# A change to a kernel

A Trainium2 kernel in Tile. Each change is traced through the code before it is run; then its result is given, and at the end why.

## The inputs

From the reference program:

~~~python
D_MODEL = 1024
BATCH = 1
SEQ = 1024
DEPTH = 1
HEAD_DIM = 64
NA_HEADS = 8
NA_WIDTH = NA_HEADS * HEAD_DIM
NA_KH = 8
NA_KW = 16
GRID_W = 64
SWA_Q_HEADS = 8
SWA_KV_HEADS = 2
SWA_WIDTH = SWA_Q_HEADS * HEAD_DIM
SWA_KV_WIDTH = SWA_KV_HEADS * HEAD_DIM
SWA_WINDOW = 128
SWA_BLOCK = 128
ROPE_THETA = 10000.0
MIX_WIDTH = NA_WIDTH + SWA_WIDTH
LN_EPS = 1e-5
MASK_VALUE = -1e30
SECTION_WIDTHS = (NA_WIDTH, NA_WIDTH, NA_WIDTH, NA_WIDTH, SWA_WIDTH, SWA_KV_WIDTH, SWA_KV_WIDTH, SWA_WIDTH)
IN_WIDTH = sum(SECTION_WIDTHS)
SPLIT_POINTS = tuple(sum(SECTION_WIDTHS[:i + 1]) for i in range(len(SECTION_WIDTHS) - 1))
DEEPNORM_ALPHA = (2.0 * DEPTH) ** 0.25
DEEPNORM_BETA = (8.0 * DEPTH) ** -0.25
kernel_name = "hymba_natten_swa_deepnorm_encoder"
_drawn_inputs = setup_inputs
def setup_inputs(seed: int = 0) -> dict:
    key = jax.random.key(seed)
    k_x, k_in, k_rpb, k_sink, k_out, k_g, k_b = jax.random.split(key, 7)
    x = jax.random.normal(k_x, (BATCH, SEQ, D_MODEL), jnp.float32)
    col_scale = jnp.concatenate([
        jnp.ones((2 * NA_WIDTH,), jnp.float32),
        jnp.full((NA_WIDTH,), DEEPNORM_BETA, jnp.float32),
        jnp.ones((NA_WIDTH + SWA_WIDTH + SWA_KV_WIDTH,), jnp.float32),
        jnp.full((SWA_KV_WIDTH,), DEEPNORM_BETA, jnp.float32),
        jnp.ones((SWA_WIDTH,), jnp.float32),
    ])
    w_in = jax.random.normal(k_in, (DEPTH, D_MODEL, IN_WIDTH), jnp.float32) * (D_MODEL ** -0.5) * col_scale
    rel_pos_bias = 0.02 * jax.random.normal(k_rpb, (DEPTH, NA_HEADS, 2 * NA_KH - 1, 2 * NA_KW - 1), jnp.float32)
    sink_logits = 0.5 * jax.random.normal(k_sink, (DEPTH, SWA_Q_HEADS), jnp.float32)
    w_out = jax.random.normal(k_out, (DEPTH, MIX_WIDTH, D_MODEL), jnp.float32) * (MIX_WIDTH ** -0.5) * DEEPNORM_BETA
    ln_gain = 1.0 + 0.02 * jax.random.normal(k_g, (DEPTH, D_MODEL), jnp.float32)
    ln_bias = 0.02 * jax.random.normal(k_b, (DEPTH, D_MODEL), jnp.float32)
    return {"x": x, "w_in": w_in, "rel_pos_bias": rel_pos_bias, "sink_logits": sink_logits,
            "w_out": w_out, "ln_gain": ln_gain, "ln_bias": ln_bias}
def setup_inputs(seed=0):
    import zlib
    import numpy as np
    out = dict(_drawn_inputs(seed))
    spreads = {}
    factors = {'rel_pos_bias': 64.0, 'sink_logits': 64.0, 'ln_gain': 7.316, 'ln_bias': 7.415}
    for name, (base, spread) in spreads.items():
        noise = np.random.default_rng([zlib.crc32(name.encode()), seed]).standard_normal(out[name].shape)
        drawn = base * np.exp(spread * noise) if base else spread * noise
        out[name] = __import__('jax').numpy.asarray(drawn.astype(out[name].dtype))
    for name, factor in factors.items():
        out[name] = (out[name] * factor).astype(out[name].dtype)
    return out
~~~

## The kernel

This version passes the check below. Parts that the changes do not touch are left out, as marked.

~~~python
from contextlib import ExitStack
import concourse.bass as bass
import concourse.tile as tile
from concourse import mybir
from concourse.masks import make_identity
F32 = mybir.dt.float32
F32R = mybir.dt.float32r
F16 = mybir.dt.float16
I32 = mybir.dt.int32
BF16 = mybir.dt.bfloat16
AF = mybir.ActivationFunctionType
ALU = mybir.AluOpType
S = 1024
D = 1024
HD = 64
GW = 64
ROWS = 16
KT = D // 128
ALPHA = 2.0 ** 0.25
EPS = 1e-5
NEG = -1e30
PSCALE = 2.0 ** 14
MSCALE = 2.0 ** -44
QSCALE = 2.0 ** -15
LTT, LPP, BP, BH, BR, ND, NA, NX, F1 = 1, 6, 2, 9, 5, 1, 1, 6, 0.2
NSPLIT, NP = 6, 2
ORDER = ["zb0", "zb1", "zb2", "kb", "qb0", "zb3", "qb1", "z0", "qb2", "k0", "qb3", "z1", "q0", "k1", "q1",
         "k2", "q2", "z2", "k3", "q3", "z3"]
NPRO = 6
NS = 21 - NPRO
NR = 8
FILL = ORDER[NPRO:]
FILL_AT = [0, 8, 17, 25, 33, 41, 49, 57, 66, 74, 81, 89, 97, 105, 112, 121, 123.5, 126, 128, 131, 136]
ZTAG = {"z3": "zv", "z1": "zc", "z2": "zs", "zb2": "zd", "z0": "ze"}
KO = (2, 3, 4, 5, 6, 7, 0, 1)
X1_AT = ((0,), (1,), (2,), (3, 4), (5,), (6, 7), (), ())
Z3_END = 119
WIN_AT = [186, 202, 218, 234]
VA_AT = [46, 49, 52, 55]
VA_STEP = [(0, 1, 1), (0, 1, 3), (1, 0, 1), (1, 0, 3)]
WO_TAG = ("wor", "wor", "raw", "raw") + ("wr",) * 5 + ("wor", "wor", "raw", "raw", "raw", "wr", "wr")
WO_SCAN = ((9, 2), (12, 4), (10, 6), (13, 8), (14, 10), (15, 13))
WO_PREV = {15: ("s", 9), 0: ("s", 10), 1: ("s", 15), 2: ("s", 12), 3: ("s", 13), 11: ("s", 14)}
WO_SCALE = 55
M_AT = [26, 42, 57, 80]
POP2_AT = (105, 112)
WO_AT = [67, 71, 75, 79, 84, 88, 93, 98]
WO_LD = [16, 22, 19, 25, 36, 39, 42, 45, 48, 112, 116, 28, 130, 130, 130, 130]
WP = 256
WIN0 = (0, 8, 24, 40)
WINW = (24, 32, 32, 24)
NROW = (11, 12)
NKEY = tuple(12 * w for w in WINW)
BOFF = (0, 23 * WINW[0], 23 * WINW[0], 23 * (WINW[0] + WINW[1]))
BTOT = 23 * (WINW[0] + WINW[1] + WINW[3])
ROPE_PERM = list(range(0, 16)) + list(range(32, 48)) + list(range(16, 32)) + list(range(48, 64))
SWAP = list(range(16, 32)) + list(range(0, 16))
def hybrid_block(ctx, tc, xT, x, wt, wv, wo, bias, sink, gain, lbias, cos, sin, bmask, out):
    nc = tc.nc
    PS = bass.MemoryType.PSUM
    const = ctx.enter_context(tc.tile_pool(name="const", bufs=1))
    big = ctx.enter_context(tc.tile_pool(name="big", bufs=8))
    wp = ctx.enter_context(tc.tile_pool(name="wp", bufs=3))
    zp = ctx.enter_context(tc.tile_pool(name="zp", bufs=1))
    dram = ctx.enter_context(tc.tile_pool(name="dram", bufs=1, space=bass.MemoryType.DRAM))
    ps2 = ctx.enter_context(tc.tile_pool(name="ps2", bufs=2, space=PS))
    ps1 = ctx.enter_context(tc.tile_pool(name="ps1", bufs=1, space=PS))
    def bank(tag):
        bufs = {"pj": 2, "s": 4, "t": 2}[tag]
        return (ps1 if bufs == 1 else ps2).tile([128, 512], F32, tag=tag, name=f"ps_{tag}", bufs=bufs)
    vd = dram.tile([4, S, 256], F16, name="vd")
    vwin = [dram.tile([4, ROWS, WINW[b] * 256], F16, name=f"vwin{b}") for b in range(4)]
    taken = [0]
    def big_tile(name, shape=(128, 2, 512), dt=F32R):
        n = taken[0]
        taken[0] += 1
        tag = "big" if n < 8 or 16 <= n < 24 or n >= 32 + NS else "big2"
        return big.tile(list(shape), dt, tag=tag, name=name)
    xh, xl, x16h, x16l = {}, {}, {}, {}
    for half in range(2):
        for k in range(KT):
            t = big_tile(f"x{half}{k}", dt=F32 if half else F32R)
            xh[half, k], xl[half, k] = t[:, 0, :], t[:, 1, :]
    zt = {}
    def zslot(name, tag="z"):
        return zp.tile([128, S], F32, tag=tag, name=name, bufs=3 if tag == "z" else 1)
    identf = const.tile([128, 128], F32, name="identf")
    make_identity(nc, identf)
    vb = zp.tile([128, 8, 2, 2, HD], F16, tag="zv", name="vb", bufs=1)
    vsc = const.tile([128, 1], F32, name="vsc")
    vrs = const.tile([128, 1], F32, name="vrs")
    zc = const.tile([128, 3], F32, name="zc")
    zi = const.tile([128, 2], F32, name="zi")
    mc = const.tile([128, 1], F32, name="mc")
    wom = const.tile([128, 16], F32, name="wom")
    wog = const.tile([128, 1], F32, name="wog")
    wos = const.tile([128, 1], F32, name="wos")
    yc = const.tile([128, 1], F32, name="yc")
    invt = const.tile([128, 2], F32, name="invt")
    NT = len(ORDER)
    unit = const.tile([128, 2], F32, name="unit")
    runit = const.tile([128, 2], F32, name="runit")
    xrs, xsc, wvs = unit[:, 0:1], runit[:, 0:1], runit[:, 1:2]
    vdq = const.tile([128, 1], F32, name="vdq")
    NW = NPRO + 1
    wm = const.tile([128, 2 * NPRO + NS], F32, name="wm")
    wg = const.tile([128, NW], F32, name="wg")
    wsc = const.tile([128, NW], F32, name="wsc")
    inv = const.tile([128, NW], F32, name="inv")
    sg = const.tile([128, 3], F32, name="sg")
    rsg = const.tile([128, 1], F32, name="rsg")
    junk = zp.tile([128, 2048], BF16, tag="ze", name="junk", bufs=1)
    warm = const.tile([128, 128], F16, name="warm")
    nc.vector.memset(warm, 0.0)
    ones = const.tile([128, 128], BF16, name="ones")
    nc.vector.memset(ones, 2.0 ** -13)
    bm = const.tile([128, 384], F32, name="bm")
    sk = const.tile([128, 8], F32, name="sk")
    nsk = const.tile([128, 8], F32, name="nsk")
    raws, parts, tiles = {}, {}, {}
    def stk(kind):
        if kind == "q":
            return tiles["kq"].tile([128, S], F16, tag="qs", name="qs", bufs=4)
        return tiles["kq"].tile([128, S], F16, tag="ks", name="ks", bufs=8)
    ENG = ("act", "dve", "pool", "sp")
    queues = {e: [] for e in ENG}
    clock = {"step": None}
    class Op:
        def __init__(self, eng, fn, deps, prio):
            self.eng, self.fn, self.deps, self.step = eng, fn, [d for d in deps if d is not None], None
            self.prio, self.born, self.lag = prio, clock["step"], 2 if eng == "sp" else 0
        def emit(self):
            self.fn()
            self.step = -1 if clock["step"] is None else clock["step"]
    def enq(eng, fn, *deps, prio=1, after=0):
        op = Op(eng, fn, deps, prio)
        if clock["step"] is not None:
            queues[eng].append(op)
        elif after:
            events.setdefault(ran[0] + after, []).append(op.emit)
        else:
            op.emit()
        return op
    ran, events = [0], {}
    def pop(eng, n, top=1, same=False):
        q = queues[eng]
        ready = [op for op in q if op.prio <= top and all(
            d.step is not None and d.step + d.lag < clock["step"] + (same and op.prio == 0 and d.eng == "act") for d in op.deps)]
        for op in sorted(ready, key=lambda op: op.prio)[:n]:
            q.remove(op)
            op.emit()
    def need(*ops):
        for op in ops:
            if op.step is None:
                need(*op.deps)
                queues[op.eng].remove(op)
                op.emit()
    NH = 2 * len(ORDER)
    NL = NH - 2 * NR
    def w_load(m):
        if m < NL:
            raw = wp.tile([128, 4, 128], F32, tag="wr", name=f"wr{m}", bufs=5)
            nc.sync.dma_start(raw, wt[m // 2, m % 2])
            raws[m] = raw
    def w_split(m):
        if m >= NH:
            return
        def hi():
            h = wp.tile([128, 4, 128], F16, tag="wh", name=f"wh{m}", bufs=4)
            l = wp.tile([128, 4, 128], F16, tag="wl", name=f"wl{m}", bufs=4)
            parts[m] = (h, l)
            nc.scalar.activation(h, raws[m], AF.Copy, scale=scale)
        def lo():
            h, l = parts[m]
            raw = raws.pop(m)
            nc.gpsimd.tensor_scalar(raw, raw, scale, 1.0, op0=ALU.mult, op1=ALU.mult)
            nc.gpsimd.tensor_sub(l, raw, h)
        g = min(m // 2, NPRO)
        scale = wsc[:, g:g + 1]
# ... lines 180 to 185 left out
    def w_scan(m):
        nc.scalar.activation(junk[:, :512], raws[m].rearrange("p k c -> p (k c)"), AF.Abs, accum_out=wm[:, m:m + 1])
# ... lines 188 to 190 left out
        ps = bank("t")
# ... lines 192 to 213 left out
    def own(kind, p, j):
        if (kind, p, j) not in stks:
            stks[kind, p, j] = stk(kind)
        return stks[kind, p, j]
    def split_hl(h, l, src, scaled, eng):
        def hi():
            if scaled:
                nc.scalar.activation(h(), src, AF.Copy, scale=QSCALE)
            else:
                nc.scalar.copy(h(), src)
        def lo():
            if scaled:
                nc.vector.scalar_tensor_tensor(l(), src, QSCALE, h(), op0=ALU.mult, op1=ALU.subtract)
            else:
                (nc.gpsimd if eng == "pool" else nc.vector).tensor_sub(l(), src, h())
        return hi, lo
    def split_q(p, half, src, dep=None):
        sl = slice(512 * half, 512 * half + 512)
        ops = []
# ... lines 233 to 241 left out
        return ops
    def split_k(p, half, src, dep=None):
        sl = slice(512 * half, 512 * half + 512)
        ops = []
# ... lines 246 to 251 left out
            def dup_(w, j=j, a=a, o=o):
                t = own(w, p, j)
                nc.gpsimd.tensor_copy(t[o, sl], t[a, sl])
# ... lines 255 to 261 left out
    def rope(ps, half):
        live = clock["step"] is not None
        sl = slice(512 * half, 512 * half + 512)
        eng, mul = ("pool", nc.gpsimd) if live else ("dve", nc.vector)
        raw = tiles["ap"].tile([128, 512], F32, tag="va", name="rp_raw", bufs=6)
        sw = tiles["ap"].tile([128, 512], F32, tag="va", name="rp_sw", bufs=6)
        o1 = enq("act", lambda: nc.scalar.activation(raw, ps, AF.Copy, scale=QSCALE), prio=0)
        o2 = enq("dve", lambda: nc.vector.stream_shuffle(sw, raw, SWAP), o1, after=2)
        o3 = enq(eng, lambda: mul.tensor_mul(raw, raw, tiles["cos"][:, sl]), o2, after=3)
        o4 = enq(eng, lambda: mul.tensor_mul(sw, sw, tiles["sin"][:, sl]), o2, after=3)
        o5 = enq(eng, lambda: mul.tensor_add(raw, raw, sw), o3, o4, after=4)
        return raw, o1, o5
# ... lines 274 to 301 left out
    def z_col(e):
        i = 0 if e in (4, 5, 6) else 1 if e == 7 else 2
        return zc[:, i:i + 1]
    groups = []
    def new_group():
        if len(groups) >= 2:
            need(*groups[-2])
        return bank("pj")
# ... lines 310 to 364 left out
    def run_to(c):
        while ran[0] < c:
            pump(1)
            ran[0] += 1
            for fn in events.pop(ran[0], ()):
                fn()
    def pump(n):
        while n > 0 and fill:
            try:
                next(fill[0])
                n -= 1
            except StopIteration:
                fill.pop(0)
    ordered = ExitStack()
    with ExitStack() as vctx:
        vp = vctx.enter_context(tc.tile_pool(name="vp", bufs=2))
        vw = vctx.enter_context(tc.tile_pool(name="vw", bufs=1))
        wvh, wvl = [], []
        wvm = vw.tile([128, KT], F32, name="wvm")
        ps = bank("t")
        for _ in range(26):
            nc.tensor.matmul(ps[:, :128], warm, warm, start=True, stop=True)
        wraw, xraw, nst = {}, {}, [0]
        def wv_stage(k):
            nst[0] += 1
            return vp.tile([128, 640], F32, tag=("wvr", "vt")[(nst[0] - 1) // 3 % 2], name="wvraw", bufs=3)
        def load_x(half, k, cuts=(0, 512)):
            raw = xraw[k] = vp.tile([128, 512], F32, tag="xr", name="xraw", bufs=4)
            for a, b in zip(cuts, cuts[1:]):
                nc.sync.dma_start(raw[:, a:b], xT[half, k, :, a:b])
                yield
            for a, b in zip(cuts, cuts[1:]):
                (nc.scalar.copy if len(cuts) == 2 else nc.vector.tensor_copy)(xh[half, k][:, a:b], raw[:, a:b])
                yield
            for a, b in zip(cuts, cuts[1:]):
                nc.vector.tensor_sub(xl[half, k][:, a:b], raw[:, a:b], xh[half, k][:, a:b].bitcast(F32))
                yield
        def load_wv(k, cuts=(0, 640)):
            raw = wraw[k] = wv_stage(k)
            for a, b in zip(cuts, cuts[1:]):
                nc.sync.dma_start(raw[:, a:b], wv[k, :, a:b])
                yield
            h = vw.tile([128, 640], F32R, name=f"wvh{k}")
            l = vw.tile([128, 640], F32R, name=f"wvl{k}")
            wvh.append(h)
            wvl.append(l)
            for a, b in zip(cuts, cuts[1:]):
                nc.scalar.copy(h[:, a:b], raw[:, a:b])
                yield
            for a, b in zip(cuts, cuts[1:]):
                (nc.gpsimd if k >= 6 else nc.vector).tensor_sub(l[:, a:b], raw[:, a:b], h[:, a:b].bitcast(F32))
                yield
        def first_tiles():
            xr = vp.tile([128, 512], F32, tag="xr", name="xraw", bufs=4)
            wr = wv_stage(0)
            h = vw.tile([128, 640], F32R, name="wvh0")
            l = vw.tile([128, 640], F32R, name="wvl0")
            wvh.append(h)
            wvl.append(l)
            for a in (0, 256):
                if a == 0:
                    nc.sync.dma_start(wr[:, :320], wv[0, :, :320])
                nc.sync.dma_start(xr[:, a:a + 256], xT[0, 0, :, a:a + 256])
            nc.sync.dma_start(wr[:, 320:], wv[0, :, 320:])
            xa, xb = xh[0, 0], xl[0, 0]
            for a in range(2):
                xs, ws = slice(256 * a, 256 * a + 256), slice(320 * a, 320 * a + 320)
                nc.scalar.copy(h[:, ws], wr[:, ws])
                nc.vector.tensor_copy(xa[:, xs], xr[:, xs])
                nc.vector.tensor_sub(xb[:, xs], xr[:, xs], xa[:, xs].bitcast(F32))
                nc.vector.tensor_sub(l[:, ws], wr[:, ws], h[:, ws].bitcast(F32))
        def wv_sum(k):
            nc.scalar.activation(junk[:, :640], wvh[k].bitcast(F32), AF.Abs, accum_out=wvm[:, k:k + 1])
        def interleave(*gens):
            gens = list(gens)
            while gens:
                gens = [g for g in gens if next(g, g) is not g]
        def v_mms(ps, t, a, k, passes=(0, 1, 2)):
            ts = slice(128 * (t % 4), 128 * (t % 4) + 128)
            cs = slice(320 * a, 320 * a + 320)
            for i in passes:
                if t < 4:
                    lh, rh = ((xh[0, k], wvh[k]), (xl[0, k], wvh[k]), (xh[0, k], wvl[k]))[i]
                else:
                    (xa, xb), (wa, wb) = (x16h[1, k], x16l[1, k]), wv16[k]
                    lh, rh = ((xa, wa), (xb, wa), (xa, wb))[i]
                ko = KO if t >= 4 else range(KT)
                nc.tensor.matmul(ps[:, :320], lh[:, ts], rh[:, cs],
                                 start=(k == ko[0] and i == 0), stop=(k == ko[-1] and i == 2))
        AXX = mybir.AxisListType.X
        xm = const.tile([128, 16], F32, name="xm")
        def x_max(half, k):
            i = 8 * half + k
            nc.vector.tensor_reduce(xm[:, i:i + 1], xh[half, k] if half else xh[half, k].bitcast(F32), axis=AXX, op=ALU.max,
                                    apply_absolute_value=True)
        def x1_load(k):
            nc.sync.dma_start(xh[1, k], xT[1, k])
        least = vw.tile([32, 2], F32, name="least")
        nc.gpsimd.memset(least[:, 0:1], 2.0 ** -16)
        nc.gpsimd.memset(least[:, 1:2], 2.0 ** -30)
        def scales():
            g2 = vw.tile([128, 2], F32, name="g2")
            ta, tb = (vw.tile([128, 2, 32], F32, name=f"t{n}") for n in "ab")
            m4 = vw.tile([32, 2, 4], F32, name="m4")
# ... lines 469 to 480 left out
        wq = [zslot(f"wq{i}") for i in range(3)] + [zslot("wq3", "zc"), zslot("wq4", "zs"), zslot("wq5", "zd")]
        wq = [t.bitcast(F16)[:, 640 * i:640 * i + 640] for t in wq for i in range(3)]
        wv16 = [(wq[2 * k], wq[2 * k + 1]) for k in range(KT)]
        def wv_again(k):
            wraw[k] = wv_stage(k)
            nc.sync.dma_start(wraw[k], wv[k])
        def wv_hi(k):
            nc.scalar.activation(wv16[k][0], wraw[k], AF.Copy, scale=wvs)
        def wv_lo(k):
            h, l = wv16[k]
            nc.vector.scalar_tensor_tensor(l, wraw.pop(k), wvs, h, op0=ALU.mult, op1=ALU.subtract)
            if k in (2, 3):
                wv_again(k - 2)
        def x0_again(k):
            xraw[k] = vp.tile([128, 512], F32, tag="xr", name="xraw2", bufs=4)
            nc.sync.dma_start(xraw[k], xT[0, k])
        def x16_part(half, k):
            raw = xh[1, k] if half else xraw.pop(k)
            if (half, k) not in x16h:
                for j in (k // 2,) if half else (2, 3, 0, 1):
                    t = big_tile(f"xf{half}{2 * j}", (128, 2, 2, 512), F16)
                    for i in range(2):
                        x16h[half, 2 * j + i], x16l[half, 2 * j + i] = t[:, i, 0, :], t[:, i, 1, :]
            h, l = x16h[half, k], x16l[half, k]
            nc.scalar.activation(h, raw, AF.Copy, scale=xsc)
            nc.vector.scalar_tensor_tensor(l, raw, xsc, h, op0=ALU.mult, op1=ALU.subtract)
            if not half and k >= 4:
                x0_again(k - 4)
        v32 = [vw.tile([128, 640], F32, name=f"v32_{t}") for t in range(8)]
        vm = vw.tile([128, 8], F32, name="vm")
        def v_out(ps, t, a, eng="act"):
            cs = slice(320 * a, 320 * a + 320)
            if t >= 4:
                nc.scalar.activation(v32[t][:, cs], ps[:, :320], AF.Copy, scale=vdq)
            else:
                (nc.scalar.copy if eng == "act" else nc.vector.tensor_copy)(v32[t][:, cs], ps[:, :320])
        def v_max(t):
            nc.vector.tensor_reduce(vm[:, t:t + 1], v32[t], axis=AXX, op=ALU.max, apply_absolute_value=True)
        tags = ("pj", "pj", "s", "s", "t", "t", "s", "s")
        banks = [bank(t) for t in tags]
        ordered.enter_context(tc.manual_schedule())
        first_tiles()
        interleave(load_x(0, 1), load_wv(1))
        for k in range(KT):
            if k + 2 < KT:
                gens = load_x(0, k + 2), load_wv(k + 2)
                for i in range(2):
                    for g in gens:
                        next(g)
            for j in X1_AT[k]:
                x1_load(j)
            wv_sum(k)
# ... lines 533 to 538 left out
            for a in range(2):
                for ts in ((0, 1), (2, 3)) if k == 0 else ((0, 1, 2, 3),) if k < KT - 1 else ((0,), (1,), (3,), (2,)):
                    for ps in (0,), (1,), (2,):
                        for t in ts:
                            v_mms(banks[2 * t + a], t, a, k, ps)
        x_max(0, 7)
        x_max(1, 6)
        x_max(1, 7)
        scales()
        for m in range(5):
            w_load(m)
        nc.sync.dma_start(bm, bmask)
        nc.sync.dma_start(sk, sink)
        def ahead(i):
            if i < KT:
                k = KO[i]
                wv_hi(k)
                x16_part(1, k)
                wv_lo(k)
        wv_hi(KO[0])
        x16_part(1, KO[0])
        for i, eng in ((0, "act"), (2, "act"), (6, "dve"), (1, "dve"), (3, "act"), (7, "act")):
            v_out(banks[i], i // 2, i % 2, eng)
        wv_lo(KO[0])
        ahead(1)
        v_out(banks[4], 2, 0)
        ahead(2)
        v_out(banks[5], 2, 1)
        nc.vector.tensor_mul(vdq, unit[:, 0:1], unit[:, 1:2])
        part = {i: bank(tags[i]) for i in (0, 1, 2, 3, 6, 7)}
        for i, k in enumerate(KO):
            ahead(i + 3)
            if 1 <= i < 5:
                w_scan(i - 1)
            if i >= 3:
                x16_part(0, (i + 1) % KT)
            for ps in ((0,), (1,), (2,)) if i < 2 else ((0, 1, 2),):
                for a in range(2):
                    for t in (0, 1, 3):
                        v_mms(part[2 * t + a], 4 + t, a, k, ps)
            if i in (4, 6):
                w_scale(i // 2 - 2)
# ... lines 581 to 583 left out
        def sum_load(i):
            if i < NS:
                sums[i] = big_tile(f"ws{i}", (128, 2, 4, 128), F32)
                nc.sync.dma_start(sums[i], wt[NPRO + i].rearrange("h p k c -> p h k c"))
        for i in range(4):
            sum_load(i)
        for t in (0, 1, 3):
            for a in range(2):
                v_out(part[2 * t + a], 4 + t, a)
        nc.vector.tensor_scalar_mul(nsk, sk, -1.0)
        for a in range(2):
            ps = bank(tags[4 + a])
            for k in KO:
                v_mms(ps, 6, a, k)
# ... lines 598 to 608 left out
        v_max(6)
        def table_load(nm, src, tag):
            tiles[nm] = zslot(nm, tag)
            nc.sync.dma_start(tiles[nm], src)
        vg = vw.tile([128, 1], F32, name="vg")
        def v_scale():
            nc.vector.tensor_reduce(vg, vm, axis=AXX, op=ALU.max)
            ps = bank("s")
            nc.tensor.transpose(ps[:, :128], vg.to_broadcast([128, 128]), identf)
            nc.vector.tensor_reduce(vg, ps[:, :128], axis=AXX, op=ALU.max)
            nc.vector.tensor_scalar_max(vg, vg, 2.0 ** -100)
            nc.vector.tensor_scalar(vg.bitcast(I32), vg.bitcast(I32), 0x7F800000, None, op0=ALU.bitwise_and)
            nc.vector.tensor_scalar_mul(vsc, vg, 2.0 ** -14)
            nc.vector.reciprocal(vrs, vsc)
            nc.vector.tensor_scalar_mul(vsc, vsc, 1.0 / PSCALE)
        vts = {}
        def v_part(t):
            if t > 0:
                vt, v3 = vts.pop(t - 1)
                nc.vector.scalar_tensor_tensor(vt[:, :, 1, :], v3, vrs, vt[:, :, 0, :], op0=ALU.mult, op1=ALU.subtract)
                nc.vector.tensor_copy(vb[:, t - 1], vt[:, 8:10])
                nc.sync.dma_start(
                    vd[:, 128 * (t - 1):128 * t, :].rearrange("q p e -> p q e"),
                    vt[:, 0:8].rearrange("p (q h) i e -> p q (h i e)", h=2))
            if t < 8:
                vt = vp.tile([128, 10, 2, HD], F16, tag=("vt", "wvr")[t % 2], name=f"vt{t}", bufs=3)
                v3 = v32[t].rearrange("p (h e) -> p h e", e=HD)
                nc.scalar.activation(vt[:, :, 0, :], v3, AF.Copy, scale=vrs)
                vts[t] = vt, v3
        def sum_w(i):
            t, c = sums[i].rearrange("p h k c -> p (h k c)"), 2 * NPRO + i
            if i >= NS - NR:
                for h in range(2):
                    raws[2 * (NPRO + i) + h] = sums[i][:, h]
            if i not in (1, 4, 7):
                nc.scalar.activation(junk[:, :1024], t, AF.Abs, accum_out=wm[:, c:c + 1])
            else:
                nc.vector.tensor_reduce(wm[:, c:c + 1], t, axis=AXX, op=ALU.add, apply_absolute_value=True)
            sum_load(i + 4)
        def at(c, fn, *a):
            events.setdefault(c, []).append(lambda: fn(*a))
        at(16, v_scale)
        at(20, table_load, "cos", cos, "zc")
# ... lines 652 to 656 left out
        at(219, w_scale, NPRO)
        fill.extend(project(n) for n in ORDER[:NPRO])
        run_to(100)
    rawp = ctx.enter_context(tc.tile_pool(name="rawp", bufs=3, reuse_waits="tile"))
    actx = ExitStack()
    tiles["kq"] = actx.enter_context(tc.tile_pool(name="kq", bufs=4, reuse_waits="tile"))
    ap = actx.enter_context(tc.tile_pool(name="ap", bufs=3, reuse_waits="tile"))
    tiles["ap"] = ap
    va = {}
    def window(b):
        bulk["last"] = bulk["step"]
        nc.sync.dma_start(vwin[b], vd.rearrange("q (r c) e -> q r (c e)", c=GW)[
            :, :, 256 * WIN0[b]:256 * (WIN0[b] + WINW[b])])
    def gather_v(p, b):
        w = WINW[b]
        t = ap.tile([128, 4, 256], F16, tag="va", name=f"va{p}_{b}", bufs=6)
        bulk["last"] = bulk["step"]
        nc.sync.dma_start(t[:4 * w], vwin[b][p].rearrange("(g i) (c e) -> (i c) g e", g=4, e=256))
        va[p, b] = t
    def unit_list():
        us = []
        for p in range(4):
            for j in range(2):
                for i in range(8):
                    us.append(("b", p, j, i, i % 2 == 1))
        for p in range(4):
            for j in range(2):
                for b in range(4):
                    for half in range(2):
                        us.append(("a", p, j, (b, half), half == 1))
        return us
    units = unit_list()
    split = [ap.tile([128, 3, 2, 128], F16, name=f"split{i}", bufs=1) for i in range(NSPLIT)]
    sns = [ap.tile([128, 388], F32, name=f"sn{i}", bufs=1) for i in range(2)]
    for t in split:
        nc.gpsimd.memset(t, 0.0)
    LD = 7
    bulk = {"last": None, "step": None}
    st = {}
    on = {}
    def geom(u):
        g, p, j, t, _ = u
        if g == "a":
            b, half = t
            w = WINW[b]
            return NKEY[b], [4 * w] * 3
        lo, hi = max(t - 1, 0), min(t + 2, 8)
        return 128 * (hi - lo), [128] * (hi - lo)
    def stage_load(u, i):
        g, p, j, t, _ = u
        n, _c = geom(u)
        if g == "a":
            b, half = t
            if half == 0 and b != 2:
                bulk["last"] = clock["step"] + 1
                bt = ap.tile([128, 23 * WINW[1]], F32, tag="bs", name="bias", bufs=BR)
                o, m = BOFF[b], 23 * WINW[b]
                nc.sync.dma_start(bt[:, :m], bias[2 * p + j, :, o:o + m])
                bv = bt[:, :m]
                ld = Op("sp", None, [], 1)
                ld.step = i
                op = enq("pool", lambda: nc.gpsimd.tensor_scalar(bv, bv, rsg, -1.0, op0=ALU.mult, op1=ALU.mult),
                         ld, prio=0)
                st["bias"] = bt, op
            o = 11 * WINW[b] * half
            st[u, "b"] = st["bias"][0][:, o:o + NROW[half] * WINW[b]], st["bias"][1]
    def stage_qk(u):
        g, p, j, t, _ = u
        n, _c = geom(u)
        ps = bank("s")
        m, end = n, 384
        if g == "a":
            b, half = t
            m, end = NROW[half] * WINW[b], 384 if half else 384 - WINW[1]
            q = stks["q", p, j][:, 512 * half + 128 * b:512 * half + 128 * b + 128]
            sl = [stks[w, p, j].rearrange("p (r c) -> p r c", c=GW)[
                :, 4 * half:4 * half + NROW[half], WIN0[b]:WIN0[b] + WINW[b]] for w in ("kh", "kl")]
            bias_t, op = st.pop((u, "b"))
            need(op)
            init = 3e38
        else:
            q = stks["q", f"b{p}", j][:, 128 * t:128 * t + 128]
            lo = max(t - 1, 0) * 128
            kv = p // 2
            sl = [stks[w, "b", kv][:, lo:lo + n] for w in ("kh", "kl")]
            bias_t = bm[:, 128 if t == 0 else 0:(128 if t == 0 else 0) + n]
            h = 2 * p + j
            init = nsk[:, h:h + 1]
        nc.tensor.matmul(ps[:, :m], q, sl[0], start=True, stop=False)
        nc.tensor.matmul(ps[:, :m], q, sl[1], start=False, stop=True)
        s0 = sns[units.index(u) % 2]
        sn = s0[:, end - m:]
        if g == "b" and t < 2:
            nc.vector.tensor_copy(s0[:, 384:385], nsk[:, h:h + 1])
        elif units.index(u) == 64:
            nc.vector.memset(s0[:, 384 - WINW[1]:384], -NEG)
        nm = ap.tile([128, 1], F32, tag="nm", name="nm", bufs=6)
        c = min(p, 1) if g == "b" else 2
        nc.vector.tensor_tensor_reduce(sn[:, :m], ps[:, :m], bias_t, sg[:, c:c + 1], init,
                                       op0=ALU.add, op1=ALU.min, accum_out=nm)
        st[u, "sn"] = sn
        st[u, "ps"] = ps
        st[u, "nm"] = nm
    def stage_exp(u):
        n, _c = geom(u)
        m = n + 1 if u[0] == "b" else n
        sn, nm = st.pop((u, "sn")), st.pop((u, "nm"))
        pt = st.pop((u, "ps"))
        k = units.index(u) % 4
        if k == 0:
            st["sm"] = ap.tile([128, 4], F32, tag="sm", name="sm", bufs=4)
        sm = st["sm"]
        st[units.index(u) // 4, "sm"] = sm
        nc.scalar.activation(pt[:, :m], sn[:, :m], AF.Exp, bias=nm, scale=-1.0, accum_out=sm[:, k:k + 1])
        st[u, "p"] = pt
    def stage_tr(u):
        g, p, j, t, _ = u
        n, ch = geom(u)
        pt = st.pop((u, "p"))
        c, m = ch[0], len(ch)
        hl = split[units.index(u) % NSPLIT]
        src = pt[:, :n].rearrange("p (k c) -> p k c", c=c)
        nc.scalar.activation(hl[:, :m, 0, :c], src, AF.Copy, scale=PSCALE)
        nc.vector.scalar_tensor_tensor(hl[:, :m, 1, :c], src, PSCALE, hl[:, :m, 0, :c],
                                       op0=ALU.mult, op1=ALU.subtract)
        tr = ap.tile([128, 6, 128], F16, tag="tr", name="tr", bufs=BH)
        nc.sync.dma_start(tr[:, :2 * m, :], hl[:, :m].rearrange("p k i c -> p (k i c)"), transpose=True)
        st[u, "tr"] = tr
    def quad(q):
        g, p, j, t, _ = units[4 * q]
        return g, p, j, t // 4 if g == "b" else t[0] // 2
    def stage_pv(q):
        ps = st[q, "o"] = bank("t")
        for m in range(4):
            u = units[4 * q + m]
            g, p, j, t, _ = u
            n, ch = geom(u)
            tr = st.pop((u, "tr"))
            c = ch[0]
            mms = []
            for i in range(len(ch)):
                if g == "a":
                    b, half = t
                    v = [va[p, b][:c, i + half, 128 * j + 64 * e:128 * j + 64 * e + 64] for e in range(2)]
                else:
                    v = [vb[:, max(t - 1, 0) + i, p // 2, e, :] for e in range(2)]
                ph, pl = tr[:c, 2 * i, :], tr[:c, 2 * i + 1, :]
                mms += [(ph, v[0]), (ph, v[1]), (pl, v[0])]
            for i, (a, b_) in enumerate(mms):
                nc.tensor.matmul(ps[:, HD * m:HD * m + HD], a, b_, start=(i == 0), stop=(i == len(mms) - 1))
    gate_ops = {}
    def stage_on(q):
        g, p, j, h = quad(q)
        ps = st.pop((q, "o"))
        ri = ap.tile([128, 4], F32, tag="ri", name="ri", bufs=4)
        nc.vector.reciprocal(ri, st.pop((q, "sm")))
        if j == 0:
            on[g, p, h] = ap.tile([128, 4, 2, HD], F32, tag="on", name="on", bufs=2)
        o, src = on[g, p, h][:, :, j, :], ps[:, :4 * HD].rearrange("p (m e) -> p m e", e=HD)
        rb = ri.unsqueeze(2).to_broadcast([128, 4, HD])
        if g == "a":
            nc.vector.tensor_mul(o, src, rb)
            return
        nc.vector.scalar_tensor_tensor(o, src, z_col(4 + p), rb, op0=ALU.mult, op1=ALU.mult)
        z = zt[4 + p].rearrange("p (t j e) -> p t j e", j=2, e=HD)[:, 4 * h:4 * h + 4, j, :]
        gate_ops.setdefault(4 + p, []).append(enq("pool", lambda: nc.gpsimd.tensor_mul(z, z, o), prio=0.6))
    def stage_ot(q):
        g, p, j, h = quad(q)
        if j == 0 or g == "b":
            return
        need(*stk_ops.get(f"z{p}", ()))
        ps = bank("t")
        o = on.pop((g, p, h))
        for i in range(4):
            nc.tensor.transpose(ps[:, 128 * i:128 * i + 128], o[:, i].rearrange("p h e -> p (h e)"), identf)
        for i in range(2):
            b = 2 * h + i
            z = zt[p].rearrange("p (r c) -> p r c", c=GW)[:, :, 16 * b:16 * b + 16]
            src = ps[:, 256 * i:256 * i + 256].rearrange("p (r c) -> p r c", c=16)
            nc.vector.scalar_tensor_tensor(z, src, z_col(p), z, op0=ALU.mult, op1=ALU.mult)
    for b in range(4):
        at(WIN_AT[b], window, b)
    run_to(48 * NPRO)
    fill.extend(project(n) for n in FILL)
    FILL_N = [48] * len(FILL) + [9, 9, 6, 12, 24]
    pumped = [0]
    def pump_to(u):
        n = 0
        for k, c in enumerate(FILL_N):
            u0, u1 = FILL_AT[k], FILL_AT[k + 1]
            n += int(c * min(max((u - u0) / (u1 - u0), 0), 1))
        pump(n - pumped[0])
        pumped[0] = max(n, pumped[0])
    mh, ml = {}, {}
    EO = (4, 5, 6, 7, 0, 1, 2, 3)
    def m_alloc(e):
        if e >= 4:
            t = zt[e].bitcast(F16).rearrange("p (t i c) -> p t i c", i=2, c=128)
            mh[e], ml[e] = t[:, :, 0, :], t[:, :, 1, :]
        else:
            t = tiles["fp"].tile([128, 2, S], F16, tag="m", name=f"m{e}", bufs=4)
            mh[e], ml[e] = t[:, 0, :].rearrange("p (t c) -> p t c", c=128), t[:, 1, :].rearrange("p (t c) -> p t c", c=128)
    def m_split(e, sl, hi, lo):
        z = zt[e].rearrange("p (t c) -> p t c", c=128)[:, sl]
        hi(mh[e][:, sl], z)
        lo(ml[e][:, sl], z, mh[e][:, sl])
    WO_SEQ = [(e, a) for a in range(2) for e in EO[:4]] + [(e, a) for e in EO[4:] for a in range(2)]
    wo_parts = {}
    wo_raw = {}
    def wo_load(n, scan=False):
        tag = ("wor" if n in (9, 10, 15) else "raw") if scan else WO_TAG[n]
        pool, bufs = (rawp, 3) if tag == "raw" else (wp, {"wr": 5, "wor": 2}[tag])
        raw = pool.tile([128, 512], F32, tag=tag, name=f"wor{n}", bufs=bufs)
        e, a = WO_SEQ[n]
        nc.sync.dma_start(raw, wo[e, :, 512 * a:512 * a + 512])
        wo_raw[("s", n) if scan else n] = raw
    wo_ops = {}
    def wo_scan(n, scan=False):
        def act():
            raw = wo_raw.pop(("s", n))
            nc.scalar.activation(raw, raw, AF.Abs, accum_out=wom[:, n:n + 1])
        def dve():
            nc.vector.tensor_reduce(wom[:, n:n + 1], wo_raw[n], axis=mybir.AxisListType.X, op=ALU.add,
                                    apply_absolute_value=True)
        load = load_ops["wo", ("s", n) if scan else n]
        wo_ops["s", n] = enq("act", act, load) if scan else enq("dve", dve, load)
    def wo_scale():
        need(*[wo_ops["s", n] for n in range(16)])
        ps = bank("t")
        nc.tensor.matmul(ps[:, :16], ones, wom.bitcast(BF16)[:, 1::2], start=True, stop=True)
        nc.vector.tensor_reduce(wog, ps[:, :16], axis=mybir.AxisListType.X, op=ALU.max)
        nc.vector.tensor_scalar_max(wog, wog, 2.0 ** -30)
        nc.vector.tensor_scalar(wog.bitcast(I32), wog.bitcast(I32), 0x7F800000, None, op0=ALU.bitwise_and)
        nc.vector.tensor_scalar(wos.bitcast(I32), wog.bitcast(I32), 0x7F800000, None, op0=ALU.bitwise_xor)
        nc.vector.tensor_scalar(yc, wog, mc, 1.0, op0=ALU.mult, op1=ALU.mult)
    def wo_split(n):
        def hi():
            if n % 2 == 0:
                if n < 8:
                    t = big_tile(f"wo{n}", (128, 2, 2, 512), F16)
                else:
                    t = tiles["fp"].tile([128, 2, 2, 512], F16, tag="wo", name=f"wo{n}", bufs=4)
                for i in range(2):
                    wo_parts[n + i] = [t[:, i, 0, :], t[:, i, 1, :]]
            if hi_eng == "act":
                nc.scalar.activation(wo_parts[n][0], wo_raw[n], AF.Copy, scale=wos)
            else:
                nc.vector.tensor_scalar_mul(wo_parts[n][0], wo_raw[n], wos)
        def lo():
            h, l = wo_parts[n]
            raw = wo_raw.pop(n)
            if q == "dve":
                nc.vector.scalar_tensor_tensor(l, raw, wos, h, op0=ALU.mult, op1=ALU.subtract)
            else:
                nc.gpsimd.tensor_scalar(raw, raw, wos, 1.0, op0=ALU.mult, op1=ALU.mult)
                nc.gpsimd.tensor_sub(l, raw, h)
# ... lines 913 to 918 left out
    def m_queue(e):
# ... lines 920 to 923 left out
        for h in range(2):
            hr = whole[:, 4 * h:4 * h + 4] if e == 7 else ap.tile([128, 4, 2, 128], F16, tag="bs", name=f"hr{e}{h}", bufs=BR)
# ... lines 926 to 931 left out
    LT, LP = LTT, LPP
    LO = LP + 4
    Q30 = LP + 3 + 4 * (len(units) // 4 - 2)
    NU = len(units)
    def out_mms(t, a, ps, es, c=(0, 512)):
        o, w = c
        cs = slice(o, o + w)
        ps = ps[:, o:o + w]
# ... lines 940 to 949 left out
    def out_head(ts, es, tag):
        for t in ts:
            if tag == "pj":
                obank[t, 0] = new_group()
                groups.append([])
            elif tag is not None:
                obank[t, 0] = bank(tag)
        for e in es:
            for t in ts:
                yield from out_mms(t, 0, obank[t, 0], [e])
    def final():
        actx.close()
        fp = ctx.enter_context(tc.tile_pool(name="fp", bufs=2, reuse_waits="tile"))
        eps = fp.tile([128, 1], F32, name="eps", bufs=1)
# ... lines 964 to 976 left out
        def x_load(t):
            if t < 8:
                xrs[t] = fp.tile([128, D], F32, tag="xr", name="xr", bufs=NX)
                nc.sync.dma_start(xrs[t], x[t])
                nc.scalar.activation(xrs[t], xrs[t], AF.Copy, scale=ALPHA)
        def residual(t, a, ps, c=(0, 512)):
            if a == 0:
                stats[t] = fp.tile([128, 8, 6], F32, tag="stats", name="stats")
            o, w = c
            xv = xrs[t][:, 512 * a + o:512 * a + o + w]
            nc.vector.scalar_tensor_tensor(xv, ps[:, o:o + w], yc, xv, op0=ALU.mult, op1=ALU.add)
            b = 128 if t == 7 else 512
            for i in range(w // b):
                nc.vector.bn_stats(stats[t][:, (512 * a + o) // b + i, :], xv[:, b * i:b * i + b])
        def row_stats(t):
            mv = fp.tile([128, 2], F32, tag="mv", name="mv")
            nc.vector.bn_aggr(mv, stats[t][:, :8 if t == 7 else 2, :])
            sd = fp.tile([128, 1], F32, tag="sd", name="sd")
            nc.scalar.activation(sd, mv[:, 1:2], AF.Sqrt, bias=eps)
            return mv, sd
        def row_scale(mv, sd):
            rstd = fp.tile([128, 1], F32, tag="rstd", name="rstd")
            nc.vector.reciprocal(rstd, sd)
            nmr = fp.tile([128, 1], F32, tag="nmr", name="nmr")
            nc.vector.scalar_tensor_tensor(nmr, mv[:, 0:1], -1.0, rstd, op0=ALU.mult, op1=ALU.mult)
            return rstd, nmr
        HP, H0, H1 = slice(0, WP), slice(WP, WP + 256), slice(WP + 256, 1024)
        def norm_ahead(t):
            nc.gpsimd.tensor_mul(xrs[t][:, HP], xrs[t][:, HP], gb[:, HP])
        def norm_last(t):
# ... lines 1007 to 1012 left out
            dr, dn = (fp.tile([128, 128], F32, name=n, bufs=1) for n in ("dr", "dn"))
# ... lines 1014 to 1023 left out
        def norm(t):
# ... lines 1025 to 1034 left out
            nc.gpsimd.tensor_add(xr[:, h1], xr[:, h1], bb[:, h1])
            nc.sync.dma_start(out[ts, h1], xr[:, h1])
        for t in range(NX):
            x_load(t)
        def finish(t, a, ps):
            residual(t, a, ps)
            halves.setdefault(t, set()).add(a)
            for n in range(normed[0], t + 1):
                if n < 7 and len(halves.get(n, ())) == 2:
                    norm(n)
                    x_load(n + NX)
                    normed[0] += 1
        halves, normed = {}, [0]
        for t, tag in ((0, "t"), (1, "t"), (2, "s")):
            obank[t, 1] = bank(tag)
            list(out_mms(t, 1, obank[t, 1], EO[:4]))
        for e in EO[4:]:
            for t, a in sorted(obank):
                list(out_mms(t, a, obank[t, a], [e]))
                if e == EO[-1]:
                    finish(t, a, obank[t, a])
        tags = iter(("pj", "t", "pj", "t", "s", "s", "s", "s"))
        for t, a in ((3, 1), (4, 1), (5, 0), (5, 1), (6, 0), (6, 1)):
            ps = bank(next(tags))
            list(out_mms(t, a, ps, EO))
            finish(t, a, ps)
        ps = bank(next(tags))
        list(out_mms(7, 0, ps, EO))
        residual(7, 0, ps)
        pn = bank("t")
        norm_ahead(7)
        for c, tag in (((0, 256), "s"), ((256, 128), "pj"), ((384, 128), "pj")):
            ps = bank(tag)
            list(out_mms(7, 1, ps, EO, c))
            residual(7, 1, ps, c)
        with tc.manual_schedule():
            norm_last(7)
    fill.extend((out_head((0,), EO[:3], "pj"), out_head((1,), EO[:3], "pj"),
                 out_head((0, 1), EO[3:4], None), out_head((2,), EO[:4], "s"),
                 out_head((3, 4), EO[:4], "s")))
    gain_tile = []
    def gain_load():
        gain_tile.append(big_tile("gb", (128, D), F32))
        nc.sync.dma_start(gain_tile[0], gain.partition_broadcast(128))
    clock["step"] = 0
    for i in range(-LD, NU + LO):
        if 0 <= i + LD < NU:
            stage_load(units[i + LD], i)
        if i < 0:
            continue
# ... lines 1085 to 1087 left out
        if i in VA_AT:
            gather_v(0, VA_AT.index(i))
        for n, at_ in WO_SCAN:
            if at_ == i:
                load_ops["wo", ("s", n)] = enq("sp", lambda n=n: wo_load(n, True), wo_ops.get(WO_PREV.get(n) if n == 15 else None))
                wo_scan(n, True)
        for n in range(16):
            if WO_LD[n] == i:
# ... lines 1096 to 1100 left out
        if i == WO_SCALE:
            wo_scale()
        for n in range(len(WO_AT)):
            if WO_AT[n] == i:
                wo_split(n)
        if i == 131:
            enq("sp", gain_load)
        if i in M_AT:
            m_queue(4 + M_AT.index(i))
        if bulk["last"] != i or (queues["sp"] and i - queues["sp"][0].born > 2):
            pop("sp", 1 if i < 118 else 3)
        if i < NU:
            u = units[i]
            if u[3] in (0, 4):
                need(*stk_ops[f"b{u[1]}", u[2], u[3] // 4])
            if u[3] == (0, 0):
                need(*stk_ops[u[1], u[2], 0], *stk_ops[u[1], u[2], 1])
            stage_qk(u)
        q, m = divmod(i - LP - 3, 4)
        if i >= Q30 + 2:
            q, m = (NU // 4 - 2, i - Q30 - 2) if i < Q30 + 4 else divmod(i - LP - 3, 4)
        elif i >= Q30:
            q, m = -1, 0
        if m == 0 and 0 <= q - 1 < NU // 4:
            stage_ot(q - 1)
        if m == 0 and 0 <= q < NU // 4:
            stage_pv(q)
        if i > Z3_END:
            pop("dve", 1, 0)
        if 0 <= i - LT < NU:
            stage_tr(units[i - LT])
        pop("act", 1, 0)
        pump_to(i + F1)
        if 0 <= q < NU // 4:
            g, p, j, h = quad(q)
            if g == "a" and p < 3 and (j, h, m) in VA_STEP:
                gather_v(p + 1, VA_STEP.index((j, h, m)))
        if m == 1 and 0 <= q < NU // 4:
            stage_on(q)
        pop("dve", ND if i < POP2_AT[1] else 2, same=True)
        if i < NU:
            stage_exp(units[i])
        pop("act", NA if i < POP2_AT[0] and len(queues["act"]) < 5 else 2)
        pop("pool", NP)
        pump_to(i + 1)
    pump(10 ** 6)
# ... lines 1147 to 1150 left out
def _host(inputs):
# ... lines 1152 to 1174 left out
    for half in range(2):
        for b in (0, 1, 3):
            r, c = rr + 8 * half, cc + 16 * b
            kr = np.repeat(np.arange(NROW[half]) + 4 * half, WINW[b])
            kc = np.tile(np.arange(WINW[b]) + WIN0[b], NROW[half])
# ... lines 1180 to 1193 left out
    sg = np.tile(np.repeat([-1.0, 1.0], 16), 2)
    arr["cos"] = np.tile(c[f], (2, 1)).astype(np.float32)
    arr["sin"] = np.tile(s[f] * sg[:, None], (2, 1)).astype(np.float32)
# ... lines 1197 to 1199 left out
_NAMES = ["xT", "x", "wt", "wv", "wo", "bias", "sink", "gain", "lbias", "cos", "sin", "bmask"]
def kernel(**inputs):
# ... lines 1202 to 1206 left out
    for name in _NAMES:
        a = host[name]
        arrays[f"in_{name}"] = a
        args.append(nc.dram_tensor(f"in_{name}", a.shape, mybir.dt.from_np(a.dtype), kind="ExternalInput").ap())
    o = nc.dram_tensor("out_0", (1024, 1024), F32, kind="ExternalOutput").ap()
    with tile.TileContext(nc, schedule_with_timeline_sim=True) as tc, ExitStack() as ctx:
        hybrid_block(ctx, tc, *args, o)
    r = run_bass_kernel_spmd(nc, [arrays], core_ids=[0])
    return r.results[0]["out_0"].reshape(1, 1024, 1024)
~~~

## The check

Each version is built for the chip and then run in the instruction-level simulator with its race detector on. The run must end, and the outputs must be finite and agree with the reference within bounds. A version can fail by a data race, a semaphore race, a deadlock, NaN or inf, wrong values, a read of memory that it has not written, or a refusal by the build. The simulator fills memory that was never written with NaN and refuses most reads of bytes that still belong to an earlier tile. Tile gives a tile its slot at its first write; tiles of one tag take their slots in the order in which the code first writes them, while other ready work may be reordered; a deadlock over slots is found when the kernel is built. The race detector takes semaphore waits and drains, with what follows from them, as order. Queue order serves between TensorE's matmuls and transposes, except in the row-tile case below; on another engine it does not order a compute instruction's write after an earlier compute instruction's read, whatever the distance. It also counts as data races, when nothing orders them, two engines on one PSUM bank and 32-partition quadrant, reads included; two matmuls from different row tiles of one tiling mode into one bank and quadrant; and two Pool instructions in which different Q7 cores both read or both write the same 16 partitions, the cores being counted from each operand's start partition. A wait on an engine's compute instruction covers its earlier compute instructions. Most reads of SBUF or PSUM bytes last written under another tensor's name are refused, padding included.

## Change 1, to the kernel above

~~~diff
--- before.py
+++ after.py
@@ -22,8 +22,8 @@
 PSCALE = 2.0 ** 14
 MSCALE = 2.0 ** -44
 QSCALE = 2.0 ** -15
-LTT, LPP, BP, BH, BR, ND, NA, NX, F1 = 1, 6, 2, 9, 5, 1, 1, 6, 0.2
-NSPLIT, NP = 6, 2
+LTT, LPP, BP, BH, BR, ND, NA, NX, F1 = 1, 6, 2, 4, 5, 1, 1, 6, 0.2
+NSPLIT, NP = 3, 2
 ORDER = ["zb0", "zb1", "zb2", "kb", "qb0", "zb3", "qb1", "z0", "qb2", "k0", "qb3", "z1", "q0", "k1", "q1",
          "k2", "q2", "z2", "k3", "q3", "z3"]
 NPRO = 6
@@ -64,10 +64,16 @@
     zp = ctx.enter_context(tc.tile_pool(name="zp", bufs=1))
     dram = ctx.enter_context(tc.tile_pool(name="dram", bufs=1, space=bass.MemoryType.DRAM))
     ps2 = ctx.enter_context(tc.tile_pool(name="ps2", bufs=2, space=PS))
-    ps1 = ctx.enter_context(tc.tile_pool(name="ps1", bufs=1, space=PS))
+    halves_s = []
+    def pair_bank():
+        return ps2.tile([128, 2, 512], F32, tag="s", name="ps_s", bufs=2)
     def bank(tag):
-        bufs = {"pj": 2, "s": 4, "t": 2}[tag]
-        return (ps1 if bufs == 1 else ps2).tile([128, 512], F32, tag=tag, name=f"ps_{tag}", bufs=bufs)
+        if tag == "s":
+            if not halves_s:
+                t = pair_bank()
+                halves_s.extend((t[:, 0, :], t[:, 1, :]))
+            return halves_s.pop(0)
+        return ps2.tile([128, 512], F32, tag=tag, name=f"ps_{tag}", bufs=2)
     vd = dram.tile([4, S, 256], F16, name="vd")
     vwin = [dram.tile([4, ROWS, WINW[b] * 256], F16, name=f"vwin{b}") for b in range(4)]
     taken = [0]
@@ -517,7 +523,7 @@
         def v_max(t):
             nc.vector.tensor_reduce(vm[:, t:t + 1], v32[t], axis=AXX, op=ALU.max, apply_absolute_value=True)
         tags = ("pj", "pj", "s", "s", "t", "t", "s", "s")
-        banks = [bank(t) for t in tags]
+        banks = {i: bank(tags[i]) for i in (0, 1, 2, 6, 3, 7, 4, 5)}
         ordered.enter_context(tc.manual_schedule())
         first_tiles()
         interleave(load_x(0, 1), load_wv(1))
@@ -565,7 +571,7 @@
         ahead(2)
         v_out(banks[5], 2, 1)
         nc.vector.tensor_mul(vdq, unit[:, 0:1], unit[:, 1:2])
-        part = {i: bank(tags[i]) for i in (0, 1, 2, 3, 6, 7)}
+        part = {i: bank(tags[i]) for i in (0, 1, 2, 6, 3, 7)}
         for i, k in enumerate(KO):
             ahead(i + 3)
             if 1 <= i < 5:
@@ -686,7 +692,7 @@
                         us.append(("a", p, j, (b, half), half == 1))
         return us
     units = unit_list()
-    split = [ap.tile([128, 3, 2, 128], F16, name=f"split{i}", bufs=1) for i in range(NSPLIT)]
+    split = [ap.tile([128, 6, 2, 128], F16, name=f"split{i}", bufs=1) for i in range(NSPLIT)]
     sns = [ap.tile([128, 388], F32, name=f"sn{i}", bufs=1) for i in range(2)]
     for t in split:
         nc.gpsimd.memset(t, 0.0)
@@ -723,7 +729,10 @@
     def stage_qk(u):
         g, p, j, t, _ = u
         n, _c = geom(u)
-        ps = bank("s")
+        if units.index(u) % 2 == 0:
+            halves_s.clear()
+            st["pair"] = pair_bank()
+        ps = st["pair"][:, units.index(u) % 2, :]
         m, end = n, 384
         if g == "a":
             b, half = t
@@ -756,6 +765,7 @@
                                        op0=ALU.add, op1=ALU.min, accum_out=nm)
         st[u, "sn"] = sn
         st[u, "ps"] = ps
+        st[units.index(u) // 2, "pair"] = st["pair"]
         st[u, "nm"] = nm
     def stage_exp(u):
         n, _c = geom(u)
@@ -768,20 +778,33 @@
         sm = st["sm"]
         st[units.index(u) // 4, "sm"] = sm
         nc.scalar.activation(pt[:, :m], sn[:, :m], AF.Exp, bias=nm, scale=-1.0, accum_out=sm[:, k:k + 1])
-        st[u, "p"] = pt
-    def stage_tr(u):
-        g, p, j, t, _ = u
-        n, ch = geom(u)
-        pt = st.pop((u, "p"))
-        c, m = ch[0], len(ch)
-        hl = split[units.index(u) % NSPLIT]
-        src = pt[:, :n].rearrange("p (k c) -> p k c", c=c)
-        nc.scalar.activation(hl[:, :m, 0, :c], src, AF.Copy, scale=PSCALE)
-        nc.vector.scalar_tensor_tensor(hl[:, :m, 1, :c], src, PSCALE, hl[:, :m, 0, :c],
-                                       op0=ALU.mult, op1=ALU.subtract)
-        tr = ap.tile([128, 6, 128], F16, tag="tr", name="tr", bufs=BH)
-        nc.sync.dma_start(tr[:, :2 * m, :], hl[:, :m].rearrange("p k i c -> p (k i c)"), transpose=True)
-        st[u, "tr"] = tr
+    def stage_tr(k):
+        pt = st.pop((k, "pair"))
+        two = [units[2 * k], units[2 * k + 1]]
+        hl = split[k % NSPLIT]
+        tr = ap.tile([128, 12, 128], F16, tag="tr", name="tr", bufs=BH)
+        sizes = [geom(u) for u in two]
+        if sizes[0] == sizes[1]:
+            n, ch = sizes[0]
+            c, m = ch[0], len(ch)
+            parts_ = [(pt[:, :, :n].rearrange("p u (k c) -> p u k c", c=c),
+                       hl.rearrange("p (u k) i c -> p u k i c", u=2)[:, :, :, :, :c], slice(None))]
+            at_ = (0, 3)
+        else:
+            at_ = (0, 3) if sizes[0][0] > sizes[1][0] else (3, 0)
+            parts_ = []
+            for j in range(2):
+                n, ch = sizes[j]
+                o, m = at_[j], len(ch)
+                parts_.append((pt[:, j, :n].rearrange("p (k c) -> p k c", c=128), hl[:, o:o + m], None))
+        for src, dst, f in parts_:
+            h, l = (dst[:, :, :, 0, :], dst[:, :, :, 1, :]) if f is not None else (dst[:, :, 0, :], dst[:, :, 1, :])
+            nc.scalar.activation(h, src, AF.Copy, scale=PSCALE)
+            nc.vector.scalar_tensor_tensor(l, src, PSCALE, h, op0=ALU.mult, op1=ALU.subtract)
+        w = 2 * (len(sizes[0][1]) + len(sizes[1][1]))
+        nc.sync.dma_start(tr[:, :w, :], hl.rearrange("p k i c -> p (k i c)")[:, :128 * w], transpose=True)
+        for j in range(2):
+            st[two[j], "tr"] = tr[:, 2 * at_[j]:]
     def quad(q):
         g, p, j, t, _ = units[4 * q]
         return g, p, j, t // 4 if g == "b" else t[0] // 2
@@ -1127,8 +1150,8 @@
             stage_pv(q)
         if i > Z3_END:
             pop("dve", 1, 0)
-        if 0 <= i - LT < NU:
-            stage_tr(units[i - LT])
+        if 0 <= i - LT < NU and (i - LT) % 2 == 1:
+            stage_tr((i - LT) // 2)
         pop("act", 1, 0)
         pump_to(i + F1)
         if 0 <= q < NU // 4:
~~~

### Trace

1. The hunks in order.
 - Constants: `BH` 9→4 (slots of tag "tr") and `NSPLIT` 6→3.
 - `ps1` goes. `pair_bank()` makes a two-bank PSUM tile of tag "s", bufs 2, and `bank("s")` deals out its halves.
 - `banks` and `part`: the allocation order becomes 0,1,2,6,3,7(,4,5).
 - `split`: [128,3,2,128] → [128,6,2,128].
 - `stage_qk`: one pair tile per two units.
 - `stage_exp` drops `st[u, "p"]`, and `stage_tr` now works on a pair with one transpose.
 - Loop: `stage_tr` runs for odd `i - LT`.

2. PSUM space. [128,2,512] F32 is 4096 bytes, two 2 KiB banks. Two slots make 4 banks, with "pj" 2 and "t" 2: eight in all. Each half is exactly one bank, so a matmul of 385 columns or fewer stays in one, and `first_mm` in one half leaves the other half's bits alone. The total is unchanged.

3. SBUF space. Split was 6×1536 = 9216 bytes and is now 3×3072 = 9216. Tag "tr" was 9×1536 = 13824 and is now 4×3072 = 12288. Space shrinks.

4. Does the first phase hold pair slots in a cycle? `banks` gives pair A to indices 2 and 6, pair B to 3 and 7. `part` gives pair C to 2 and 6, D to 3 and 7. The `v_out` calls run 0,2,6,1,3,7 and then 4,5, all before any `part` matmul. The first second-half matmuls go a=0: 0,2,6, then a=1: 1,3,7. C is written first and needs A's readers `v_out(banks[2])` and `v_out(banks[6])`; D needs B's. Had the old order stayed, the pairing would have been (2,3),(6,7); the new one follows the evacuation. `scales` is partly left out; all eight banks are held while it runs, and its visible tiles are SBUF.

5. `v_scale` calls `bank("s")` and takes half 0 of a new pair E, leaving half 1 in `halves_s`. Can the leftover hurt? E's slot was C's, whose readers are emitted before. Unit 0 runs `halves_s.clear()`, so the half is never dealt out in the attention loop. Nothing reads the unwritten half. `project` and `evac` are left out; the printed group allocator takes "pj".

6. Pair slots in the loop. Pair k is allocated at i=2k, and its second half is used at 2k+1. `stage_tr` runs when i-1 is odd, so pair k at i=2k+2: i=2 → 0, i=64 → 31, i=128 → 63. Pair k+1 is allocated at i=2k+2 before that, in pair k-1's slot, whose last readers were emitted at i=2k. Thus pair 2 (i=4) follows the copies of pair 0 (i=2). Two slots suffice and all waits point backwards.

7. Is every probability written before `stage_tr` reads it? `stage_exp(units[i])` comes at the end of iteration i, so unit 2k+1 is done at i=2k+1 and the copies come at 2k+2. In group "a", half 0 writes scores for 11w columns, but exp covers n=12w. For w=32, sn starts at 0 and columns 352..383 hold 1e30, giving 0; for w=24 it starts at 88 and ends at 376, still inside. Half-0 units have even index, so they always use `sns[0]`, which unit 64 fills. The full `pt[:, :, :n]` is written in both halves.

8. Shapes by pair. Group "b" units 0,1: sizes 256 and 384, unequal; `at_` = (3,0). Unit 1 fills blocks 0-2, unit 0 blocks 3-4, w = 2·5 = 10, and 1280 columns are sent. Unit 0 reads `tr[:, 6:]` at indices 0..3, that is 6..9, all delivered. Units 2,3 and 4,5 are 384 each: w=12, offsets 0 and 6. Units 6,7 are 384 and 256: `at_`=(0,3), w=10. Pair 31 ends "b" at unit 63, so no pair mixes groups. In "a", a pair is both halves of one b, so equal: c=96 or 128, m=3.

9. Padding at c=96: columns 96..127 of each block keep the memset zeros or earlier data of the same split tile, so the transpose reads written bytes. `stage_pv` takes only `tr[:c, ...]`, so those rows do not matter.

10. Operand patterns. Equal case: source free dims (2,3,c) with steps 512, c, 1; destination steps 768, 256, 1 and its low part 128 further on. At most three free dims. The instruction has one PSUM input (`src`) and one SBUF input (`h`), and the skill allows one PSUM tensor. It also says one instruction may read several PSUM banks, and 768 elements is below ScalarE's PSUM limit of 4K. Likely legal.

11. PSUM conflicts. While PE writes half 1 and DVE reads it, ACT's exp works on half 0: different banks. In `stage_tr` the Vector operation reads `h`, so it follows ACT's copy of the same banks. In the unequal case, ACT's second copy on bank 1 may overlap DVE on bank 0. Tile orders same-bank accesses of different engines within a tensor. No pair of engines meets unordered.

12. "tr" slots. `stage_pv(q)` runs at i=4q+9, before that iteration's `stage_tr` place, and pairs 2q..2q+3 have been sent by then (the last at 4q+8). That is four tiles. Pair 2q+4 comes at i=4q+10, after the matmuls that free pair 2q. At the end q=30 is delayed to i=131: pairs 60-63 are live, and pair 62 (i=126) takes pair 58's slot, freed by q=29 at i=125. Exactly four, never five. The earlier matmuls need only work emitted earlier, so no slot cycle.

13. Split reuse: pair k+3 overwrites `split[k % 3]` after the DMA of pair k, six iterations later; Tile's write-after-read wait covers it. Every transpose is issued from SP, one stream.

14. Tail. The "s" fill items lie at 128-131 and 131-136, after unit 127, and `halves_s` was cleared at unit 126. obank[2,0] and [3,0] share P1; [4,0] and [2,1] share P2. P1 needs pair 62 (copied at i=126), P2 pair 63 (i=128). In `final` both halves of P1 and P2 are finished in the `EO[4:]` loop. (6,0),(6,1) take P3; (7,0) and the 256-column piece take P4. `out_mms` and `norm_last` are partly left out; the printed allocations close without a cycle.

15. Names: `parts_`, `at_`, `two` and `sizes` are local; `ps1` has no remaining printed use. `bank("s")` returns a view, which is sliced as `xh` views are. `st[k, "pair"]` is set twice with one tile and popped once.

16. Weighing. No fault was found. The riskiest new access is the single two-bank read with a 12-block transpose into four "tr" slots. It is closed by `(i - LT) % 2 == 1` placing pair 2q+4 after `stage_pv(q)`, and by the `at_` offsets matching `tr[:, 2 * at_[j]:]`. The remaining doubt is a builder limit on the wider transpose, on which the Trainium skill gives no bound that is exceeded. The forecast is a pass.

Verdict before the run: it passes the check (chance of passing: 86 in 100).

### Result

The version passed the check. It also gave the right result on a Trainium2 chip.

## Why change 1 passed

A near version deadlocked:

~~~text
DeadlockException: Deadlock detected!
Tile ps_s_2091 (needed by I-2092, InstMatmult from kernel.py::753) is waiting for a slot of tag 's' of pool 'ps2' (bufs=2); all of that tag's slots are held by ps_s_2062, ps_s_946.
If the tiles on a line above must be live at the same time, raise bufs= for their tag or give some of them another tag.
  line 1234, in kernel: with tile.TileContext(nc, schedule_with_timeline_sim=True) as tc, ExitStack() as ctx:
~~~

From that version to this one:

~~~diff
--- before.py
+++ after.py
@@ -731,4 +731,5 @@
         n, _c = geom(u)
         if units.index(u) % 2 == 0:
+            halves_s.clear()
             st["pair"] = pair_bank()
         ps = st["pair"][:, units.index(u) % 2, :]
~~~

It could most easily have broken in the two-slot tag "s". `v_scale` takes one `bank("s")`, which opens a pair and leaves its second half in `halves_s`. In this version `halves_s.clear()` at unit 0 discards that half, so the pair's last use is `v_scale`'s reduce and its slot comes free. The attention loop then has both slots. Pair k+1 is opened in `stage_qk` at i=2k+2, ahead of pair k's `stage_tr` in the same iteration. It takes the slot of pair k-1, whose copies were emitted at i=2k.

Without the line, the leftover half waits for the next `bank("s")`, the output heads near the end of the loop. Its tile stays live across the loop, leaving one slot. In the order of the code, the next pair's matmul comes before the copies that would release the current pair.

The message shows this state: `ps_s_2091`, needed by an `InstMatmult`, waits while `ps_s_2062` and the much older `ps_s_946` hold both slots. The one added line can only drop an undealt half, and in the printed code only `v_scale` leaves one before the loop, so `ps_s_946` is its pair. That `ps_s_2062` is the preceding loop pair is read from its number, which lies close to 2091; the message gives no origins.

The deciding rule, from code and message: a tile holds its slot until its last use, and one half still to be used holds both banks.

The trace in hindsight. Step 5 decided it: it found the half that `v_scale` leaves over and closed it with `halves_s.clear()`. It asked whether the leftover could hurt but did not say how: the held pair would take one of two slots for the whole loop. Step 6 supplied the other part, that two slots suffice. Step 16 ranked a different access riskiest.



The result settles the doubt about the 12-block transpose: it builds, and the chip run was right. Steps 4 and 14 rested partly on left-out lines (`scales`, `out_mms`, `norm_last`), and step 5 on `project` and `evac`; the pass shows no slot cycle there.

To carry over. When single buffers are merged into paired tiles dealt out by halves, look for an odd number of takes before a loop: an undealt half that is used later keeps the whole pair's slot, so check where it is discarded.
